# A change to a kernel

A Trainium2 kernel in Tile for eight cores. Each change is traced through the code before it is run; then its result is given, and at the end why.

## The inputs

From the reference program:

~~~python
D_MODEL = 2048
BATCH = 1
SEQ = 256
DEPTH = 1
MIX_WIDTH = D_MODEL
ATTN_WIDTH = MIX_WIDTH // 2
SSM_WIDTH = MIX_WIDTH - ATTN_WIDTH
HEAD_DIM = 128
N_HEADS = ATTN_WIDTH // HEAD_DIM
DILATED_PATTERNS = ((128, 1), (512, 4), (2048, 16))
N_BUCKETS = 32
MAX_DISTANCE = 2048
SSM_GROUP = 16
N_SSM_GROUPS = SSM_WIDTH // SSM_GROUP
SSM_STATE = 64
D_FF = 5632
EPS = 1e-6
DT_MIN = 0.001
DT_MAX = 0.1
NEG_INF = -1e30
kernel_name = 'hybrid_dilated_attn_s5_macaron'
~~~

## The kernel

This version passes the check below. Parts that the changes do not touch are left out, as marked.

~~~python
import math
from contextlib import ExitStack
import numpy as np
import concourse.bass as bass
from concourse import mybir
from concourse.masks import make_identity
BF = mybir.dt.bfloat16
F32 = mybir.dt.float32
F16 = mybir.dt.float16
ACT = mybir.ActivationFunctionType
OP = mybir.AluOpType
AX = mybir.AxisListType
GROUPS = [list(range(8))]
EPS = 1e-6
P = 128
def input_shard_spec():
# ... lines 17 to 21 left out
    for n in ("mix_norm", "ffn2_norm", "rel_bias", "ssm_d", "glu_b", "ssm_log_dt"):
        spec[n] = (None, a)
    for n in ("ssm_lambda_re", "ssm_lambda_im"):
        spec[n] = (None, a, None)
    for n in ("ssm_b_re", "ssm_b_im", "ssm_c_re", "ssm_c_im"):
        spec[n] = (None, a, None, None)
    return spec
def _bias_rows():
    d = 255 - np.arange(384)
    dist = np.maximum(d, 0)
    df = np.maximum(dist, 16).astype(np.float32)
    large = 16 + (np.log(df / np.float32(16)) / np.float32(math.log(2048 / 16)) * np.float32(16)).astype(np.int32)
    bucket = np.where(dist < 16, dist, np.minimum(large, 31))
    cnt = (dist <= 128).astype(np.int32) + (dist % 4 == 0) + (dist % 16 == 0)
    valid = (d >= 0) & (cnt > 0)
    rows = np.zeros((33, 384), np.float32)
    rows[bucket, np.arange(384)] = valid
    rows[32] = np.where(valid, np.log(np.maximum(cnt, 1)), -1e30)
    return rows
def kernel(tc, ins, outs):
    nc = tc.nc
    out = outs[0]
    with ExitStack() as es:
        cst = es.enter_context(tc.sbuf_pool(name="cst", bufs=1))
        wp = es.enter_context(tc.sbuf_pool(name="wp", bufs=1))
        ap_ = es.enter_context(tc.sbuf_pool(name="act", bufs=1))
        tmp = es.enter_context(tc.sbuf_pool(name="tmp", bufs=2))
        ps = es.enter_context(tc.psum_pool(name="ps", bufs=6))
        pss = es.enter_context(tc.psum_pool(name="pss", bufs=2))
        dr = es.enter_context(tc.tile_pool(name="dr", bufs=1, space=bass.MemoryType.DRAM))
        def big():
            return ps.tile([P, 512], F32, name="big")
        def sml(shape=(P, 512), dt=F32):
            return pss.tile(list(shape), dt, name="sml")
        pid = nc.sync.partition_id()
        su = tc.sbuf_pool(name="setup", bufs=1)
        sup = su.__enter__()
        wq = []
        def wdma(dst, src, depth=3):
            i = nc.sync.dma_start(dst, src)
            if len(wq) >= depth:
                tc.add_manual_dep(i.ins, wq[-depth].ins.name,
                                  mybir.DependencyInfo(mybir.DependencyClass.Sync, mybir.DependencyReason.DATA),
                                  reason="load pacing")
            wq.append(i)
            return i
# ... lines 68 to 84 stand in the diff
                for g, nm in enumerate(("ffn1_w_gate", "ffn1_w_up")):
                    wdma(wgu1[:, k0:k0 + nk, g, c0:c1],
                         ins[nm][0, k0 * P:(k0 + nk) * P, c0:c1].rearrange("(k p) f -> p k f", p=P))
        def load_down(nm, first=None):
            w = wp.tile([P, 44, 256], BF, name="wd")
            full = ins[nm][0].rearrange("(r f) d -> r f d", f=704)
            for j in range(5):
                wdma(w[:, j * 8:(j + 1) * 8, :], full[:, j * P:(j + 1) * P, :].rearrange("r p d -> p r d"))
            tail = full[:, 640:704, :].rearrange("(i j) p d -> j p i d", j=2)
            for j in range(2):
                wdma(w[j * 64:(j + 1) * 64, 40:44, :], tail[j])
            return w
        wd1 = load_down("ffn1_w_down")
        xs = sup.tile([P, 2, 256], BF, name="xs")
        wdma(xs[:], ins["x"][0, :, bass.ds(pid * 256, 256)].rearrange("(t p) d -> p t d", p=P))
        win = wp.tile([P, 4, 16, P], BF, name="win")
        for s in (3, 0, 1, 2):
            for h in range(2):
                wdma(win[:, s, h * 8:(h + 1) * 8], ins["w_in"][0, h * 1024:(h + 1) * 1024, bass.ds(pid * P + s * 1024, P)]
                     .rearrange("(k p) f -> p k f", p=P))
        wglu = wp.tile([P, 8, P], BF, name="wglu")
        wdma(wglu[:], ins["glu_w"][0].rearrange("(k p) f -> p k f", p=P))
# ... lines 107 to 141 stand in the diff
        nc.vector.memset(onesf[:], 1.0)
        ssq = cst.tile([P, 4], F32, name="ssq")
        junk = wp.tile([P, 2048], BF, name="wtail")
        for h in range(2):
            nc.vector.scalar_tensor_tensor(junk[:, 0:1024], xn[:, 0, h * 1024:(h + 1) * 1024], 1.0,
                                           xn[:, 0, h * 1024:(h + 1) * 1024], OP.mult, OP.mult,
                                           accum_out=ssq[:, 2 * h:2 * h + 1])
            nc.scalar.activation(junk[:, 1024:2048], xn[:, 1, h * 1024:(h + 1) * 1024], ACT.Square,
                                 accum_out=ssq[:, 2 * h + 1:2 * h + 2])
        g1ps = sml((P, 16), BF)
        nc.tensor.transpose(g1ps[:], sm1[:], idb[0:16, 0:16])
        g1t = cst.tile([P, 16], F32, name="g1t")
        nc.scalar.activation(g1t[:], g1ps[:], ACT.Copy)
        xts = []
        for q in range(4):
            pt = ps.tile([P, 4, 256], BF, name="big")
            xts.append(pt)
            for kq in range(4):
                k = 4 * q + kq
                for t in range(2):
                    nc.tensor.transpose(pt[:, kq, t * P:(t + 1) * P], xn[:, t, k * P:(k + 1) * P], idb[:])
        def mean_eps(dst, src, n):
            nc.vector.tensor_scalar(dst, src, 1.0 / n, EPS, OP.mult, OP.add)
        def rsq(dst, src, n):
            nc.gpsimd.tensor_tensor(dst, src, mhalf[:, 0:n], OP.pow)
        def bcast(cols, name, copy_engine=None):
            b = sml((P, 256))
            for t in range(2):
                dg = tmp.tile([P, P], F32, name="dg")
                nc.vector.tensor_scalar(dg[:], idf[:], cols[:, t:t + 1], None, OP.mult)
                nc.tensor.matmul(b[:, t * P:(t + 1) * P], onesf[:], dg[:], start=True, stop=True)
            sb = ap_.tile([P, 256], F32, name=name)
            nc.vector.tensor_copy(sb[:], b[:])
            return sb
        ms1 = cst.tile([P, 2], F32, name="ms1")
        nc.vector.tensor_tensor(ms1[:], ssq[:, 0:2], ssq[:, 2:4], OP.add)
# ... lines 178 to 184 stand in the diff
        sbc = ap_.tile([P, 256], F32, name="sbc")
# ... lines 186 to 342 stand in the diff
                    for r in range(2):
                        nc.tensor.matmul(kps[:, j, i, :], em[:, 2 * j + r, i].rearrange("p g c -> p (g c)"),
                                         ctb[:, r, 32 * i:32 * i + 32], start=(r == 0), stop=(r == 1))
            for i in range(4):
                nc.vector.tensor_copy(ktf[32 * i:32 * i + 32, :, 32 * i:32 * i + 32], kps[:, :, i, :])
# ... lines 348 to 354 stand in the diff
        hidA, hidB, hidT = hid_buffers(F16)
        hg = [ap_.tile([P, 8, 256], F16, name=f"hg{d}") for d in range(2)]
        st1 = ap_.tile([P, 8, 2], F32, name="st1")
        st2 = ap_.tile([P, 8, 2], F32, name="st2")
        coll = es.enter_context(ExitStack())
        cc = coll.enter_context(tc.collective(
            replica_groups=GROUPS, shared_outs=[t[:] for t in (hidA, *hidB, hidT, *hg, st1)], sems=8))
        sems = list(cc.sems)
        def next_collective(tiles, n):
            nonlocal cc
            coll.close()
            cc = coll.enter_context(tc.collective(replica_groups=GROUPS, shared_outs=[t[:] for t in tiles], sems=n))
            sems[:] = list(cc.sems)
        def gather(dst, src, pat="R p f -> S p R f"):
            s = sems.pop(0)
            cc.remote_dma_broadcast_einops(dst, src, remote_sem=s, repeat=pat)
            cc.wait_inc(s, 16, acquire=[dst])
        def ffn_hidden(wgu, mov, korder, finish, dt, hA, hB, hT, hooks):
            wt_ = wp.tile([P, 2048], BF, name="wtail")
            wt = wt_[:].rearrange("p (k f) -> p k f", f=P)
            pA = [big() for _ in range(3)]
            for n, k in enumerate(korder):
                for j in range(3):
                    for g in range(2):
                        nc.tensor.matmul(pA[j][:, g * 256:(g + 1) * 256], wgu[:, k, g, j * P:(j + 1) * P], mov(k),
                                         start=(n == 0 and g == 0), stop=(n == 15), skip_group_check=True)
                hooks(n)
            hA_l = ap_.tile([P, 3, 256], dt, name="hAl")
# ... lines 383 to 391 stand in the diff
                    for n, k in enumerate(korder):
                        nc.tensor.matmul(pB[:, g * 256:(g + 1) * 256], wgu[:, k, g, (3 + j) * P:(4 + j) * P], mov(k),
                                         start=(n == 0), stop=(n == 15))
                hB_l = tmp.tile([P, 256], dt, name="hBl")
                finish(pB[:, 0:256], pB[:, 256:512], hB_l[:])
                gather(hB[j][:], hB_l[:])
                hooks(17 + j)
            pT = big()
            for n, k in enumerate(korder):
                nc.tensor.matmul(pT[:, 0:256], wt[:, k, :], mov(k), start=(n == 0), stop=(n == 15))
            hT_l = tmp.tile([P, 256], dt, name="hTl")
# ... lines 403 to 408 stand in the diff
                res += [(hB[j][:, r, :], (3 + j) * 8 + r) for r in range(8)]
            res += [(hT[:, 2 * i + 1, :], 40 + i) for i in range(4)]
            return res
        def finish1(pg, pu, dst, lo=0, hi=P):
            s1_ = tmp.tile([P, 256], F32, name="f2")
            nc.scalar.activation(s1_[lo:hi], pg, ACT.Silu)
# ... lines 415 to 421 stand in the diff
        for d in range(2):
            pt = sml((P, 256), BF)
            for t in range(2):
                nc.tensor.transpose(pt[:, t * P:(t + 1) * P], xs[:, t, d * P:(d + 1) * P], idb[:])
            nc.scalar.activation(xo[:, d, :], pt[:], ACT.Copy)
        su.__exit__(None, None, None)
        mix = es.enter_context(tc.sbuf_pool(name="mix", bufs=1, reuse_waits="tile"))
        warm = cst.tile([P, 1], F32, name="warm")
        def table(f):
            nc.scalar.activation(warm[:], mhalf[:, 0:1], f)
        table(ACT.Gelu_apprx_tanh)
        h1 = ap_.tile([P, 2, 256], F32, name="h1")
        kt = hid_tiles(hidA, hidB, hidT)
        def norm_send(h, gcol, dsts, stdst, tagn, dt, scale):
            sq = mix.tile([P, 2, 256], F32, name="sq")
            def half(d):
                hb = tmp.tile([P, 256], dt, name="hb")
                if scale is None:
                    nc.vector.tensor_scalar(hb[:], h[:, d, :], smt[:, gcol + d:gcol + d + 1], None, OP.mult)
                else:
                    nc.vector.scalar_tensor_tensor(hb[:], h[:, d, :], smt[:, gcol + d:gcol + d + 1], scale[:],
                                                   OP.mult, OP.mult)
                gather(dsts[d], hb[:])
                nc.scalar.activation(sq[:, d, :], h[:, d, :], ACT.Square)
            def stats():
                sp = sml((P, 2))
                for t in range(2):
                    for d in range(2):
                        nc.tensor.matmul(sp[:, t:t + 1], sq[:, d, t * P:(t + 1) * P], onesf[:, 0:1],
                                         start=(d == 0), stop=(d == 1))
                sl = cst.tile([P, 2], F32, name="sl" + tagn)
                nc.vector.tensor_copy(sl[:], sp[:])
                gather(stdst[:], sl[:])
                ss = cst.tile([P, 2], F32, name="ss" + tagn)
                nc.vector.tensor_reduce(ss[:], stdst[:].rearrange("p r t -> p t r"), AX.X, OP.add)
                ms = cst.tile([P, 2], F32, name="ms" + tagn)
                mean_eps(ms[:], ss[:], 2048.0)
                rs = cst.tile([P, 2], F32, name="rs" + tagn)
# ... lines 460 to 463 left out
        pD = [big() for _ in range(2)]
# ... lines 465 to 468 left out
        def down_done(d):
            nc.vector.scalar_tensor_tensor(h1[:, d, :], pD[d][:, 0:256], 32.0, xo[:, d, :], OP.mult, OP.add)
# ... lines 471 to 478 left out
        def load_gu2(d, c0, c1):
            for r0 in (0, 4):
                for g, nm in enumerate(("ffn2_w_gate", "ffn2_w_up")):
                    wdma(wgu2[:].rearrange("p (r d) g f -> p r d g f", d=2)[:, r0:r0 + 4, d, g, c0:c1],
                         ins[nm][0].rearrange("(r d p) f -> p r d f", d=2, p=P)[:, r0:r0 + 4, d, c0:c1])
# ... lines 484 to 504 left out
        rsx = cst.tile([P, 2], F32, name="rsx")
# ... lines 506 to 509 left out
        rbm = bcast(rsx, "rb")
        us = mix.tile([P, 64, 4], BF, name="us")
        nc.vector.tensor_tensor(us[:].rearrange("p a b -> p (a b)"), pU[:, 0:256], rbm[:], OP.mult)
        em2 = cst.tile([P, 2], F32, name="em2")
        nc.vector.tensor_tensor(em2[:], msm[:], s2e[:], OP.mult)
        mix3 = ap_.tile([P, 3, 8, 256], BF, name="hidA")
        yall, gyall, atall = (mix3[:, i] for i in range(3))
        next_collective([mix3], 3)
        proj(0, 1)
        pX = big()
        X4 = pX[:].rearrange("p (r i k) -> p r i k", r=2, i=4)
        for i in range(4):
            for r in range(2):
                for t in range(4):
                    nc.tensor.matmul(X4[:, r, i, :], ptz[:, i, 2 * (3 - t) + r, :], us[:, :, t],
                                     start=(t == 0), stop=(t == 3))
        pY = big()
        Y3 = pY[:, 0:256].rearrange("p (k t) -> p k t", t=4)
        for t in range(4):
            nc.tensor.matmul(Y3[:, :, t:4], ktz[:, t, :], us[:, :, 0:4 - t], start=(t == 0), stop=False, skip_group_check=True)
        proj(1, 1)
        sqk = mix.tile([P, 512], F32, name="sqk")
        nc.scalar.activation(sqk[:], pQK[:], ACT.Square)
        qs = mix.tile([P, 256], F32, name="qs")
        ks = mix.tile([P, 256], F32, name="ks")
        nc.scalar.activation(qs[:], pQK[:, 0:256], ACT.Copy, scale=smt[:, 4:5])
        proj(2, 1)
        sp4 = sml((P, 4))
        for c in range(4):
            nc.tensor.matmul(sp4[:, c:c + 1], sqk[:, c * P:(c + 1) * P], onesf[:, 0:1], start=True, stop=True)
        vs = mix.tile([P, 2, P], BF, name="vs")
        for t in range(2):
            nc.scalar.activation(vs[:, t], pV[:, t * P:(t + 1) * P], ACT.Copy, scale=rsx[:, t:t + 1])
        m1 = mix.tile([P, 2, 256], F32, name="m1")
        m2 = mix.tile([P, 2, 256], F32, name="m2")
# ... lines 545 to 552 stand in the diff
        rqk = cst.tile([P, 4], F32, name="rqk")
        for s in range(2):
            nc.vector.scalar_tensor_tensor(rqk[:, 2 * s:2 * s + 2], sp4[:, 2 * s:2 * s + 2], 1.0 / P, em2[:], OP.mult, OP.add)
        rqk2 = cst.tile([P, 4], F32, name="rqk2")
# ... lines 557 to 564 stand in the diff
        rkb = sml((P, 256))
        for t in range(2):
            dg = tmp.tile([P, P], F32, name="dg")
            nc.scalar.activation(dg[:], idf[:], ACT.Copy, scale=rqk2[:, 2 + t:3 + t])
            nc.tensor.matmul(rkb[:, t * P:(t + 1) * P], onesf[:], dg[:], start=True, stop=True)
        ksg = mix.tile([P, 256], F32, name="ksg")
        nc.scalar.activation(ksg[:], pQK[:, 256:512], ACT.Copy, scale=smt[:, 5:6])
        nc.vector.tensor_tensor(ks[:], ksg[:], rkb[:], OP.mult)
# ... lines 573 to 579 stand in the diff
        gather(yall, yg[:])
        table(ACT.Exp)
        pO = big()
        sm_l, pbs = [], []
        for t in range(2):
            n = (t + 1) * P
            pS = big()
            nc.tensor.matmul(pS[:, 0:n], qs[:, t * P:(t + 1) * P], ks[:, 0:n], start=True, stop=True)
            lg = mix.tile([P, 256], F32, name=f"lg{t}")
            nc.vector.scalar_tensor_tensor(lg[:, 0:n], pS[:, 0:n], rq[:, t:t + 1], bias[:, 256 - n:256], OP.mult, OP.add)
            nm = cst.tile([P, 1], F32, name=f"nm{t}")
            nc.vector.tensor_reduce(nm[:], lg[:, 0:n], AX.X, OP.max, negate=True)
            pe = mix.tile([P, 256], F32, name=f"pe{t}")
            sm_ = cst.tile([P, 1], F32, name=f"sme{t}")
            nc.scalar.activation(pe[:, 0:n], lg[:, 0:n], ACT.Exp, bias=nm[:], accum_out=sm_[:])
            sm_l.append(sm_)
            pbs.append(pe)
        hb_ = cst.tile([P, 1], F32, name="hbias")
        nc.vector.tensor_scalar(hb_[:], smt[:, 7:8], 0.5, None, OP.mult)
        yh = mix.tile([P, 256], F32, name="yh")
        for t in range(2):
            n = (t + 1) * P
            nc.vector.reciprocal(sm_l[t][:], sm_l[t][:])
            pb = mix.tile([P, 256], BF, name=f"pb{t}")
            nc.vector.tensor_scalar(pb[:, 0:n], pbs[t][:, 0:n], sm_l[t][:], None, OP.mult)
            tp = sml((P, 256), BF)
            for b in range(t + 1):
                nc.tensor.transpose(tp[:, b * P:(b + 1) * P], pb[:, b * P:(b + 1) * P], idb[:])
            pt_ = mix.tile([P, 256], BF, name=f"pt{t}")
            nc.scalar.activation(pt_[:, 0:n], tp[:, 0:n], ACT.Copy)
            for b in range(t + 1):
                nc.tensor.matmul(pO[:, t * P:(t + 1) * P], vs[:, b], pt_[:, b * P:(b + 1) * P], start=(b == 0), stop=(b == t))
        nc.vector.tensor_scalar(yh[:], yg[:], 0.5, None, OP.mult)
        at = mix.tile([P, 256], BF, name="at")
        nc.scalar.activation(at[:], pO[:, 0:256], ACT.Copy)
# ... lines 615 to 619 left out
        nc.scalar.activation(tg[:], pG[:, 0:256], ACT.Tanh, bias=hb_[:], scale=0.5)
        gy = mix.tile([P, 256], BF, name="gy")
        nc.vector.scalar_tensor_tensor(gy[:], tg[:], 1.0, yh[:], OP.add, OP.mult)
        gather(gyall, gy[:])
        table(ACT.Silu)
        xnr = ap_.tile([P, 2, 8, 256], BF, name="xn")
        h2g = [xnr[:, d] for d in range(2)]
        next_collective([xnr, st2], 3)
        h2 = ap_.tile([P, 2, 256], F32, name="h2")
        half2, stats2 = norm_send(h2, 2, h2g, st2, "b", BF, None)
        pW = [big() for _ in range(2)]
        def proj_out(src, base, d):
            for r in range(8):
                nc.tensor.matmul(pW[d][:, 0:256], wout[:, base + r, d * P:(d + 1) * P], src[:, r, :],
# ... lines 634 to 636 left out
        for d in range(2):
            proj_out(gyall, 8, d)
            nc.vector.tensor_tensor(h2[:, d, :], pW[d][:, 0:256], h1[:, d, :], OP.add)
            half2(d)
        hidA2, hidB2, hidT2 = hid_buffers(BF)
        xgr = ap_.tile([P, 2, 8, 256], BF, name="xg")
# ... lines 643 to 645 left out
        def hooks2(n):
            nonlocal rs2, rb2, hrs
            if n == 3:
                _, rs2 = stats2()
                hrs = cst.tile([P, 2], F32, name="hrs")
                nc.vector.tensor_scalar(hrs[:], rs2[:], 0.5, None, OP.mult)
                next_collective([hidA2, *hidB2, hidT2, xgr], 7)
            if n == 9:
                rb2 = bcast(rs2, "rb")
        def finish2(pg, pu, dst, lo=0, hi=P):
            t1_ = tmp.tile([P, 256], F32, name="f1")
            nc.vector.tensor_tensor(t1_[0:hi - lo], pg, rb2[0:hi - lo], OP.mult)
            s1_ = tmp.tile([P, 256], F32, name="f2")
# ... lines 659 to 661 left out
        h2n = ap_.tile([P, 2, 256], F32, name="xo")
        for t in range(2):
            pt = sml((P, 256))
            for d in range(2):
                nc.tensor.transpose(pt[:, d * P:(d + 1) * P], h2[:, d, t * P:(t + 1) * P], idf[:])
            nc.scalar.activation(h2n[:, t, :], pt[:], ACT.Copy)
        kt2 = hid_tiles(hidA2, hidB2, hidT2)
        pF = [big() for _ in range(2)]
# ... lines 670 to 673 left out
        def down2_done(t):
            ob = tmp.tile([P, 256], BF, name="ob")
            nc.vector.scalar_tensor_tensor(ob[:], pF[t][:, 0:256], hrs[:, t:t + 1], h2n[:, t, :], OP.mult, OP.add)
# ... lines 677 to 684 left out
~~~

## The check

Each version is built for the chip and then run in the instruction-level simulator with its race detector on. The run must end, and the outputs must be finite and agree with the reference within bounds. A version can fail by a data race, a semaphore race, a deadlock, NaN or inf, wrong values, a read of memory that it has not written, or a refusal by the build. The simulator fills memory that was never written with NaN and refuses most reads of bytes that still belong to an earlier tile. Tile gives a tile its slot at its first write; tiles of one tag take their slots in the order in which the code first writes them, while other ready work may be reordered; a deadlock over slots is found when the kernel is built.

## Change 1, to the kernel above

~~~diff
--- before.py
+++ after.py
@@ -68,17 +68,38 @@
         order = es.enter_context(tc.manual_schedule(engines={
             mybir.EngineType.PE, mybir.EngineType.DVE, mybir.EngineType.Activation, mybir.EngineType.Pool,
             mybir.EngineType.SP}))
-        sm1 = sup.tile([16, P], BF, name="sm1")
-        nc.scalar.dma_start(sm1[:], ins["ffn1_norm"][0].rearrange("(k p) -> k p", p=P))
         xn = ap_.tile([P, 2, 2048], BF, name="xn")
         for h in range(2):
             for t in range(2):
                 nc.sync.dma_start(xn[:, t, h * 1024:(h + 1) * 1024],
                                   ins["x"][0, t * P:(t + 1) * P, h * 1024:(h + 1) * 1024])
+        sm1 = sup.tile([16, P], BF, name="sm1")
+        sm = sup.tile([16, P], BF, name="sm")
+        ldr = sup.tile([4, 2], BF, name="ldr")
+        braw = sup.tile([P, 2, 4, 16], BF, name="braw")
+        craw = sup.tile([P, 2, 64], BF, name="craw")
+        par = (np.arange(P)[:, None] // 16) % 2 == (np.arange(P)[None, :] // 64)
+        steps = np.concatenate([np.arange(1, 5), 4 * np.arange(1, 65)])
+        cns_d = nc.inline_tensor(np.concatenate([np.tile(steps[None], (P, 1)), par], 1).astype(np.float32), name="cnst")
+        cns = sup.tile([P, 196], F32, name="cns")
+        rows_d = nc.inline_tensor(_bias_rows(), name="biasrows")
+        rows = sup.tile([33, 384], F32, name="rows")
+        relb = sup.tile([32, 1], BF, name="relb")
+        nc.scalar.dma_start(sm1[:], ins["ffn1_norm"][0].rearrange("(k p) -> k p", p=P))
+        nc.scalar.dma_start(sm[8:12, :], ins["ssm_lambda_re"][0].rearrange("(i g) p -> i (g p)", g=2))
+        nc.scalar.dma_start(sm[12:16, :], ins["ssm_lambda_im"][0].rearrange("(i g) p -> i (g p)", g=2))
+        nc.scalar.dma_start(ldr[:], ins["ssm_log_dt"][0].rearrange("(i g) -> i g", g=2))
         idf = cst.tile([P, P], F32, name="idf")
         make_identity(nc, idf[:])
         mhalf = cst.tile([P, 8], F32, name="mhalf")
         nc.gpsimd.memset(mhalf[:], -0.5)
+        nc.gpsimd.dma_start(cns[:], cns_d[:])
+        nc.gpsimd.dma_start(sm[0:2, :], ins["mix_norm"][0].rearrange("(k p) -> k p", p=P))
+        nc.gpsimd.dma_start(sm[2:4, :], ins["ffn2_norm"][0].rearrange("(k p) -> k p", p=P))
+        nc.gpsimd.dma_start(sm[4:5, :], ins["q_norm"][0:1, :])
+        nc.gpsimd.dma_start(sm[5:6, :], ins["k_norm"][0:1, :])
+        nc.gpsimd.dma_start(sm[6:7, :], ins["ssm_d"][0:1, :])
+        nc.gpsimd.dma_start(sm[7:8, :], ins["glu_b"][0:1, :])
         wgu1 = wp.tile([P, 16, 2, 704], BF, name="wgu")
         for (c0, c1, nk) in ((0, 384, 4), (384, 704, 4)):
             for k0 in range(0, 16, nk):
@@ -107,35 +128,6 @@
         wout = wp.tile([P, 16, 256], BF, name="wout")
         for h in range(2):
             wdma(wout[:, h * 8:(h + 1) * 8], ins["w_out"][0, h * 1024:(h + 1) * 1024, :].rearrange("(k p) f -> p k f", p=P))
-        sm = sup.tile([32, P], BF, name="sm")
-        ldt = sup.tile([32, 2], BF, name="ldt")
-        nc.gpsimd.dma_start(sm[0:2, :], ins["mix_norm"][0].rearrange("(k p) -> k p", p=P))
-        nc.gpsimd.dma_start(sm[2:4, :], ins["ffn2_norm"][0].rearrange("(k p) -> k p", p=P))
-        nc.gpsimd.dma_start(sm[4:5, :], ins["q_norm"][0:1, :])
-        nc.gpsimd.dma_start(sm[5:6, :], ins["k_norm"][0:1, :])
-        nc.gpsimd.dma_start(sm[6:7, :], ins["ssm_d"][0:1, :])
-        nc.gpsimd.dma_start(sm[7:8, :], ins["glu_b"][0:1, :])
-        nc.gpsimd.dma_start(sm[8:12, :], ins["ssm_lambda_re"][0].rearrange("(i g) p -> i (g p)", g=2))
-        nc.gpsimd.dma_start(sm[12:16, :], ins["ssm_lambda_im"][0].rearrange("(i g) p -> i (g p)", g=2))
-        ldr = sup.tile([4, 2], BF, name="ldr")
-        nc.gpsimd.dma_start(ldr[:], ins["ssm_log_dt"][0].rearrange("(i g) -> i g", g=2))
-        braw = sup.tile([P, 2, 4, 16], BF, name="braw")
-        craw = sup.tile([P, 2, 64], BF, name="craw")
-        for r, (bn, cn) in enumerate((("ssm_b_re", "ssm_c_re"), ("ssm_b_im", "ssm_c_im"))):
-            nc.gpsimd.dma_start(braw[:, r], ins[bn][0].rearrange("(i g) p c -> (g p) i c", g=2))
-            nc.gpsimd.dma_start(craw[:, r], ins[cn][0].rearrange("g c p -> (g c) p"))
-        par = (np.arange(P)[:, None] // 16) % 2 == (np.arange(P)[None, :] // 64)
-        par_d = nc.inline_tensor(par.astype(np.float32), name="parmask")
-        parm = sup.tile([P, 2, 64], F32, name="parm")
-        nc.gpsimd.dma_start(parm[:], par_d[:].rearrange("a (b c) -> a b c", b=2))
-        kk_d = nc.inline_tensor(np.tile(np.arange(1, 65, dtype=np.float32)[None], (P, 1)), name="kkrow")
-        kk = sup.tile([P, 64], F32, name="kk")
-        nc.gpsimd.dma_start(kk[:], kk_d[:])
-        rows_d = nc.inline_tensor(_bias_rows(), name="biasrows")
-        rows = sup.tile([33, 384], F32, name="rows")
-        nc.gpsimd.dma_start(rows[:], rows_d[:])
-        relb = sup.tile([32, 1], BF, name="relb")
-        nc.gpsimd.dma_start(relb[:], ins["rel_bias"][:, :])
         idb = cst.tile([P, P], BF, name="idb")
         nc.vector.tensor_copy(idb[:], idf[:])
         onesf = cst.tile([P, P], F32, name="onesf")
@@ -178,7 +170,26 @@
         mean_eps(ms1[:], ms1[:], 2048.0)
         rs1 = cst.tile([P, 2], F32, name="rs1")
         rsq(rs1[:], ms1[:], 2)
-        rb1 = bcast(rs1, "rb1")
+        b1 = sml((P, 256))
+        for t in range(2):
+            dg = tmp.tile([P, P], F32, name="dg")
+            nc.vector.tensor_scalar(dg[:], idf[:], rs1[:, t:t + 1], None, OP.mult)
+            nc.tensor.matmul(b1[:, t * P:(t + 1) * P], onesf[:], dg[:], start=True, stop=True)
+        rb1 = ap_.tile([P, 256], F32, name="rb1")
+        nc.scalar.activation(rb1[:], b1[:], ACT.Copy)
+        for r, (bn, cn) in enumerate((("ssm_b_re", "ssm_c_re"), ("ssm_b_im", "ssm_c_im"))):
+            nc.scalar.dma_start(braw[:, r], ins[bn][0].rearrange("(i g) p c -> (g p) i c", g=2))
+            nc.scalar.dma_start(craw[:, r], ins[cn][0].rearrange("g c p -> (g c) p"))
+        nc.scalar.dma_start(rows[:], rows_d[:])
+        nc.scalar.dma_start(relb[:], ins["rel_bias"][:, :])
+        em = sup.tile([P, 8, 4, 2, 16], BF, name="em")
+        nc.gpsimd.memset(em[:], 0.0)
+        ktf = sup.tile([P, 4, P], F32, name="ktf")
+        nc.gpsimd.memset(ktf[:], 0.0)
+        ptz = cst.tile([P, 4, 8, P], BF, name="ptz")
+        nc.gpsimd.memset(ptz[:], 0.0)
+        xin = cst.tile([P, 2, 4, 64], BF, name="xin")
+        nc.gpsimd.memset(xin[:, :, :, 0:1], 0.0)
         xg = ap_.tile([P, 16, 256], F16, name="xg")
         for k in range(16):
             nc.vector.scalar_tensor_tensor(xg[:, k, :], xts[k // 4][:, k % 4, :], g1t[:, k:k + 1], rb1[:], OP.mult, OP.mult)
@@ -186,157 +197,140 @@
         scol = cst.tile([P, 2], F32, name="scol")
         sinv = cst.tile([P, 2], F32, name="sinv")
         s2e = cst.tile([P, 2], F32, name="s2e")
-        smt = ptz = gz = ktz = cos2 = sinf = nsin = rt = xin = bias = None
+        c4 = lambda t: t.rearrange("p (a b) -> p a b", b=64)
+        smt = gz = ktz = cos2 = sinf = nsin = rt = bias = None
         def setup():
-            nonlocal smt, ptz, gz, ktz, cos2, sinf, nsin, rt, xin, bias
+            nonlocal smt, gz, ktz, cos2, sinf, nsin, rt, bias
             G = nc.vector
-            s4 = lambda n: sup.tile([P, 4], F32, name=n)
-            TWO_PI_PARTS = (6.28125, 0.0019350051879882812, 3.019916050561733e-07)
+            s4 = lambda n, *sh: sup.tile([P, *sh, 4], F32, name=n)
             MAGIC = 12582912.0
-            def sincos(ang, sh, tag):
-                mk = lambda n: (cst if (tag, n) == ("tb", "si") else sup).tile([P] + list(sh), F32, name=tag + n)
-                n_, r_, t_ = mk("n"), mk("r"), mk("t")
-                G.tensor_scalar(n_[:], ang, 1.0 / (2 * math.pi), None, OP.mult)
-                G.tensor_scalar(n_[:], n_[:], MAGIC, None, OP.add)
+            C1 = 6.28125
+            C2 = 2 * math.pi - C1
+            def reduce_angle(ang, r_, n_):
+                G.tensor_scalar(n_[:], ang, 1.0 / (2 * math.pi), MAGIC, OP.mult, OP.add)
                 G.tensor_scalar(n_[:], n_[:], MAGIC, None, OP.subtract)
-                src = ang
-                for c in TWO_PI_PARTS:
-                    G.tensor_scalar(t_[:], n_[:], c, None, OP.mult)
-                    G.tensor_tensor(r_[:], src, t_[:], OP.subtract)
-                    src = r_[:]
+                G.scalar_tensor_tensor(r_[:], n_[:], -C1, ang, OP.mult, OP.add)
+                G.scalar_tensor_tensor(r_[:], n_[:], -C2, r_[:], OP.mult, OP.add)
                 G.tensor_scalar(r_[:], r_[:], 3.1415925, -3.1415925, OP.min, OP.max)
-                si, co = mk("si"), mk("co")
-                nc.scalar.activation(si[:], r_[:], ACT.Sin)
-                nc.vector.scalar_tensor_tensor(t_[:], r_[:], -1.0, r_[:], OP.mult, OP.max)
-                G.tensor_scalar(t_[:], t_[:], -1.0, math.pi / 2, OP.mult, OP.add)
-                nc.scalar.activation(co[:], t_[:], ACT.Sin)
-                return si, co, r_
-            smps = sml((P, 16), BF)
-            nc.tensor.transpose(smps[:], sm[0:16, :], idb[0:16, 0:16])
-            smt = cst.tile([P, 16], F32, name="smt")
+            smps = sml((P, 20), BF)
+            nc.tensor.transpose(smps[:, 0:16], sm[0:16, :], idb[0:16, 0:16])
+            ldx = sup.tile([4, 2, 64], BF, name="ldx")
+            nc.vector.tensor_copy(ldx[:], ldr[:].unsqueeze(2).to_broadcast([4, 2, 64]))
+            nc.tensor.transpose(smps[:, 16:20], ldx[:].rearrange("a b c -> a (b c)"), idb[0:4, 0:4])
+            smt = cst.tile([P, 20], F32, name="smt")
             nc.vector.tensor_copy(smt[:], smps[:])
             lre, lim = smt[:, 8:12], smt[:, 12:16]
-            ldx = sup.tile([4, 2, 64], BF, name="ldx")
-            nc.vector.tensor_copy(ldx[:], ldr[:].unsqueeze(2).to_broadcast([4, 2, 64]))
-            ldps = sml((P, 4), BF)
-            nc.tensor.transpose(ldps[:], ldx[:].rearrange("a b c -> a (b c)"), idb[0:4, 0:4])
             dt = s4("dt")
-            nc.scalar.activation(dt[:], ldps[:], ACT.Exp)
+            nc.scalar.activation(dt[:], smt[:, 16:20], ACT.Exp)
+            hpi = sup.tile([P, 1], F32, name="hpi")
+            nc.vector.memset(hpi[:], math.pi / 2)
             nc.vector.tensor_scalar(sbc[:], rb1[:], 1.0, 0.0625, OP.min, OP.mult)
             nc.vector.tensor_scalar(scol[:], rs1[:], 1.0, 0.0625, OP.min, OP.mult)
             nc.vector.tensor_tensor(sinv[:], ms1[:], rs1[:], OP.mult)
+            lsq = sup.tile([P, 2, 4], F32, name="lsq")
+            nc.vector.tensor_tensor(lsq[:].rearrange("p a b -> p (a b)"), smt[:, 8:16], smt[:, 8:16], OP.mult)
+            th, ad, rlq = s4("th"), s4("ad"), s4("rlq")
+            G.tensor_tensor(th[:], lim, dt[:], OP.mult)
+            G.tensor_tensor(ad[:], lre, dt[:], OP.mult)
+            G.tensor_tensor(rlq[:], lsq[:, 0], lsq[:, 1], OP.add)
+            thn, thr = s4("thn"), s4("thr")
+            adj = sup.tile([P, 4, 4], F32, name="adj")
+            bj = lambda c: c.unsqueeze(1).to_broadcast([P, 4, 4])
+            G.tensor_tensor(adj[:], bj(ad[:]), cns[:, 0:4].unsqueeze(2).to_broadcast([P, 4, 4]), OP.mult)
+            mag = sup.tile([P, 4, 4], F32, name="mag")
+            nc.scalar.activation(mag[:], adj[:], ACT.Exp)
+            reduce_angle(th[:], thr, thn)
+            nc.vector.reciprocal(rlq[:], rlq[:])
             nc.vector.tensor_scalar(sinv[:], sinv[:], 1.0, 16.0, OP.max, OP.mult)
             nc.vector.scalar_tensor_tensor(s2e[:], scol[:], EPS, scol[:], OP.mult, OP.mult)
-            th, ad = s4("th"), s4("ad")
-            G.tensor_tensor(ad[:], lre, dt[:], OP.mult)
-            G.tensor_tensor(th[:], lim, dt[:], OP.mult)
-            mag, r4 = s4("mag"), s4("r4")
-            nc.scalar.activation(mag[:], ad[:], ACT.Exp)
-            nc.scalar.activation(r4[:], ad[:], ACT.Exp, scale=4.0)
-            si1, co1, thr = sincos(th[:], [4], "sc")
+            ang = sup.tile([P, 4, 68], F32, name="ang")
+            an = sup.tile([P, 4, 68], F32, name="an")
+            ar_ = sup.tile([P, 4, 68], F32, name="ar")
+            G.tensor_tensor(ang[:], cns[:, 0:68].unsqueeze(1).to_broadcast([P, 4, 68]),
+                            thr[:].unsqueeze(2).to_broadcast([P, 4, 68]), OP.mult)
+            reduce_angle(ang[:], ar_, an)
+            si = cst.tile([P, 4, 68], F32, name="si")
+            co = sup.tile([P, 4, 68], F32, name="co")
+            nc.scalar.activation(si[:], ar_[:], ACT.Sin)
+            G.scalar_tensor_tensor(an[:], ar_[:], -1.0, ar_[:], OP.mult, OP.max)
+            nc.scalar.activation(co[:], an[:], ACT.Sin, bias=hpi[:], scale=-1.0)
             pw = sup.tile([P, 5, 2, 4], F32, name="pw")
-            G.tensor_tensor(pw[:, 1, 0], mag[:], co1[:], OP.mult)
-            G.tensor_tensor(pw[:, 1, 1], mag[:], si1[:], OP.mult)
-            def cmul(dr_, di_, ar, ai, br, bi, t1, t2):
-                G.tensor_tensor(t1, ar, br, OP.mult)
-                G.tensor_tensor(t2, ai, bi, OP.mult)
-                G.tensor_tensor(dr_, t1, t2, OP.subtract)
-                G.tensor_tensor(t1, ar, bi, OP.mult)
-                G.tensor_tensor(t2, ai, br, OP.mult)
-                G.tensor_tensor(di_, t1, t2, OP.add)
-            t1, t2 = s4("t1"), s4("t2")
-            for j in (2, 3, 4):
-                cmul(pw[:, j, 0], pw[:, j, 1], pw[:, 1, 0], pw[:, 1, 1], pw[:, j - 1, 0], pw[:, j - 1, 1], t1[:], t2[:])
-            zr, lq, cfr, cfi = s4("zr"), s4("lq"), s4("cfr"), s4("cfi")
+            nc.vector.memset(pw[:, 0, 0], 1.0)
+            nc.vector.memset(pw[:, 0, 1], 0.0)
+            G.tensor_tensor(pw[:, 1:5, 1], mag[:], si[:, :, 0:4].rearrange("p i j -> p j i"), OP.mult)
+            G.tensor_tensor(pw[:, 1:5, 0], mag[:], co[:, :, 0:4].rearrange("p i j -> p j i"), OP.mult)
+            zr, cf, t1, t2 = s4("zr"), s4("cf", 2), s4("t1", 2), s4("t2", 2)
+            zi = pw[:, 1, 1]
+            G.tensor_tensor(t1[:, 1], zi, lre, OP.mult)
+            G.tensor_tensor(t2[:, 0], zi, lim, OP.mult)
             G.tensor_scalar(zr[:], pw[:, 1, 0], 1.0, None, OP.subtract)
-            zi = pw[:, 1, 1]
-            G.tensor_tensor(t1[:], lre, lre, OP.mult)
-            G.tensor_tensor(t2[:], lim, lim, OP.mult)
-            G.tensor_tensor(lq[:], t1[:], t2[:], OP.add)
-            nc.vector.reciprocal(lq[:], lq[:])
-            G.tensor_tensor(t1[:], zr[:], lre, OP.mult)
-            G.tensor_tensor(t2[:], zi, lim, OP.mult)
+            G.tensor_tensor(t1[:, 0], zr[:], lre, OP.mult)
+            G.scalar_tensor_tensor(t2[:, 1], zr[:], -1.0, lim, OP.mult, OP.mult)
             G.tensor_tensor(t1[:], t1[:], t2[:], OP.add)
-            G.tensor_tensor(cfr[:], t1[:], lq[:], OP.mult)
-            G.tensor_tensor(t1[:], zi, lre, OP.mult)
-            G.tensor_tensor(t2[:], zr[:], lim, OP.mult)
-            G.tensor_tensor(t1[:], t1[:], t2[:], OP.subtract)
-            G.tensor_tensor(cfi[:], t1[:], lq[:], OP.mult)
-            ee = sup.tile([P, 4, 2, 4, 16], F32, name="ee")
-            e1, e2 = sup.tile([P, 4, 16], F32, name="e1"), sup.tile([P, 4, 16], F32, name="e2")
-            bc = lambda c: c.unsqueeze(2).to_broadcast([P, 4, 16])
-            cmul(ee[:, 0, 0], ee[:, 0, 1], bc(cfr[:]), bc(cfi[:]), braw[:, 0], braw[:, 1], e1[:], e2[:])
-            for j in (1, 2, 3):
-                cmul(ee[:, j, 0], ee[:, j, 1], bc(pw[:, 1, 0]), bc(pw[:, 1, 1]), ee[:, j - 1, 0], ee[:, j - 1, 1], e1[:], e2[:])
-            em = sup.tile([P, 8, 4, 2, 16], BF, name="em")
-            nc.gpsimd.memset(em[:], 0.0)
-            for h in range(2):
-                G.tensor_copy(em[h * 64:(h + 1) * 64, :, :, h, :],
-                              ee[h * 64:(h + 1) * 64].rearrange("p a b i c -> p (a b) i c"))
-            ang = sup.tile([P, 4, 64], F32, name="ang")
-            th4 = s4("th4")
-            G.tensor_scalar(th4[:], thr[:], 4.0, None, OP.mult)
-            G.tensor_tensor(ang[:], kk[:].unsqueeze(1).to_broadcast([P, 4, 64]),
-                            th4[:].unsqueeze(2).to_broadcast([P, 4, 64]), OP.mult)
-            siT, coT, _ = sincos(ang[:], [4, 64], "tb")
-            cos2 = cst.tile([P, 2, 256], F32, name="cos2")
+            G.tensor_tensor(cf[:], t1[:], rlq[:].unsqueeze(1).to_broadcast([P, 2, 4]), OP.mult)
+            pr, pi = pw[:, 0:4, 0], pw[:, 0:4, 1]
+            q1, q2 = sup.tile([P, 2, 4, 4], F32, name="q1"), sup.tile([P, 2, 4, 4], F32, name="q2")
+            G.tensor_tensor(q1[:, 0], pr, bj(cf[:, 0]), OP.mult)
+            G.scalar_tensor_tensor(q2[:, 0], pi, -1.0, bj(cf[:, 1]), OP.mult, OP.mult)
+            G.tensor_tensor(q1[:, 1], pr, bj(cf[:, 1]), OP.mult)
+            G.tensor_tensor(q2[:, 1], pi, bj(cf[:, 0]), OP.mult)
+            pc = sup.tile([P, 2, 4, 4], F32, name="pc")
+            G.tensor_tensor(pc[:], q1[:], q2[:], OP.add)
+            w4 = lambda a: a.unsqueeze(3).to_broadcast([P, 4, 4, 16])
+            b4 = lambda r: braw[:, r].unsqueeze(1).to_broadcast([P, 4, 4, 16])
+            e1 = [sup.tile([P, 4, 4, 16], F32, name=f"e1{r}") for r in range(2)]
+            e2 = [sup.tile([P, 4, 4, 16], F32, name=f"e2{r}") for r in range(2)]
+            G.tensor_tensor(e1[0][:], w4(pc[:, 0]), b4(0), OP.mult)
+            G.tensor_tensor(e2[0][:], w4(pc[:, 1]), b4(1), OP.mult)
+            G.tensor_tensor(e1[1][:], w4(pc[:, 0]), b4(1), OP.mult)
+            G.tensor_tensor(e2[1][:], w4(pc[:, 1]), b4(0), OP.mult)
+            em5 = em[:].rearrange("p (j r) i g c -> p j r i g c", r=2)
+            for r, op in ((0, OP.subtract), (1, OP.add)):
+                for h in range(2):
+                    sl = slice(h * 64, (h + 1) * 64)
+                    G.tensor_tensor(em5[sl, :, r, :, h, :], e1[r][sl], e2[r][sl], op)
+            cmk = sup.tile([P, 2, 2, 64], BF, name="cmk")
             for r in range(2):
-                G.tensor_copy(cos2[:, r], coT[:].rearrange("p a b -> p (a b)"))
-            sinf = siT[:].rearrange("p a b -> p (a b)")
-            nsin = cst.tile([P, 256], F32, name="nsin")
-            G.tensor_scalar(nsin[:], sinf, -1.0, None, OP.mult)
-            rt = cst.tile([P, 2, 4, 64], F32, name="rt")
-            for r in range(2):
-                G.tensor_copy(rt[:, r], r4[:].unsqueeze(2).to_broadcast([P, 4, 64]))
-            G.memset(rt[:, :, :, 0:1], 0.0)
-            xin = cst.tile([P, 2, 4, 64], BF, name="xin")
-            G.memset(xin[:, :, :, 0:1], 0.0)
+                G.tensor_tensor(cmk[:, r], craw[:, r].unsqueeze(1).to_broadcast([P, 2, 64]),
+                                cns[:, 68:196].rearrange("p (a b) -> p a b", a=2), OP.mult)
             yield 1
             rl = sup.tile([33, P], F32, name="rl")
             nc.vector.memset(rl[32:33, :], 1.0)
             nc.vector.tensor_copy(rl[0:32, :], relb[:].to_broadcast([32, P]))
+            cos2 = cst.tile([P, 2, 256], F32, name="cos2")
+            nc.scalar.activation(c4(cos2[:, 0]), co[:, :, 4:68], ACT.Copy)
+            nc.scalar.activation(c4(cos2[:, 1]), co[:, :, 4:68], ACT.Copy)
+            sinf = si[:, :, 4:68]
+            nsin = cst.tile([P, 4, 64], F32, name="nsin")
+            nc.scalar.activation(nsin[:], sinf, ACT.Copy, scale=-1.0)
+            rt = cst.tile([P, 2, 4, 64], F32, name="rt")
+            for r in range(2):
+                G.tensor_copy(rt[:, r], mag[:, 3, :].unsqueeze(2).to_broadcast([P, 4, 64]))
+            G.memset(rt[:, :, :, 0:1], 0.0)
+            yield 2
             bps = sml((P, 384))
             nc.tensor.matmul(bps[:], rl[:], rows[:], start=True, stop=True)
             bsb = sup.tile([P, 384], F32, name="bsb")
-            nc.vector.tensor_copy(bsb[:], bps[:])
+            nc.scalar.activation(bsb[:], bps[:], ACT.Copy)
             skew = dr.tile([1, P * 385], F32, name="skew")
-            nc.gpsimd.dma_start(skew[0].rearrange("(p l) -> p l", l=385)[:, 0:384], bsb[:])
+            nc.scalar.dma_start(skew[0].rearrange("(p l) -> p l", l=385)[:, 0:384], bsb[:])
             bias = cst.tile([P, 256], F32, name="bias")
-            nc.gpsimd.dma_start(bias[:], skew[0, 127:127 + P * 384].rearrange("(p l) -> p l", l=384)[:, 0:256])
-            yield 2
-            ptz = cst.tile([P, 4, 8, P], BF, name="ptz")
-            nc.gpsimd.memset(ptz[:], 0.0)
+            nc.scalar.dma_start(bias[:], skew[0, 127:127 + P * 384].rearrange("(p l) -> p l", l=384)[:, 0:256])
+            cps = sml((P, 2, P), BF)
+            for r in range(2):
+                nc.tensor.transpose(cps[:, r], cmk[:, r].rearrange("p a b -> p (a b)"), idb[:])
+            ctb = sup.tile([P, 2, P], BF, name="ctb")
+            ctf = sup.tile([P, 2, P], F32, name="ctf")
+            nc.vector.tensor_copy(ctb[:, 0], cps[:, 0])
+            nc.vector.tensor_scalar(ctb[:, 1], cps[:, 1], -1.0, None, OP.mult)
+            nc.vector.tensor_copy(ctf[:], cps[:])
+            yield 3
             eps_ = sml((P, 8, P), BF)
             for j in range(8):
                 nc.tensor.transpose(eps_[:, j, :], em[:, j].rearrange("p i g c -> p (i g c)"), idb[:])
             for i in range(4):
                 nc.vector.tensor_copy(ptz[32 * i:32 * i + 32, i], eps_[32 * i:32 * i + 32])
-            cmk = sup.tile([P, 2, 2, 64], BF, name="cmk")
-            ctb = sup.tile([P, 2, P], BF, name="ctb")
-            ctf = sup.tile([P, 2, P], F32, name="ctf")
-            cps = sml((P, 2, P), BF)
-            for r in range(2):
-                G.tensor_tensor(cmk[:, r], craw[:, r].unsqueeze(1).to_broadcast([P, 2, 64]), parm[:], OP.mult)
-                nc.tensor.transpose(cps[:, r], cmk[:, r].rearrange("p a b -> p (a b)"), idb[:])
-            nc.vector.tensor_copy(ctf[:], cps[:])
-            nc.vector.tensor_copy(ctb[:, 0], cps[:, 0])
-            nc.vector.tensor_scalar(ctb[:, 1], cps[:, 1], -1.0, None, OP.mult)
-            gz = cst.tile([P, 8, P], BF, name="gz")
-            g1, g2 = sup.tile([P, 4, 32], F32, name="g1"), sup.tile([P, 4, 32], F32, name="g2")
-            c3 = lambda r: ctf[:, r].rearrange("p (i c) -> p i c", i=4)
-            for t in range(4):
-                ar = pw[:, t + 1, 0].unsqueeze(2).to_broadcast([P, 4, 32])
-                ai = pw[:, t + 1, 1].unsqueeze(2).to_broadcast([P, 4, 32])
-                dg_ = lambda r: gz[:, 2 * t + r, :].rearrange("p (i x) -> p i x", x=32)
-                G.tensor_tensor(g1[:], c3(0), ar, OP.mult)
-                G.tensor_tensor(g2[:], c3(1), ai, OP.mult)
-                G.tensor_tensor(dg_(0), g1[:], g2[:], OP.subtract)
-                G.tensor_tensor(g1[:], c3(0), ai, OP.mult)
-                G.tensor_tensor(g2[:], c3(1), ar, OP.mult)
-                G.tensor_tensor(g1[:], g1[:], g2[:], OP.add)
-                G.tensor_scalar(dg_(1), g1[:], -1.0, None, OP.mult)
-            ktf = sup.tile([P, 4, P], F32, name="ktf")
-            nc.gpsimd.memset(ktf[:], 0.0)
+            yield 4
             kps = sml((32, 4, 4, 32))
             for j in range(4):
                 for i in range(4):
@@ -348,7 +342,18 @@
             ktz = cst.tile([P, 4, P], BF, name="ktz")
             nc.vector.scalar_tensor_tensor(ktz[:, 0, :], idf[:], smt[:, 6:7], ktf[:, 0, :], OP.mult, OP.add)
             nc.vector.tensor_copy(ktz[:, 1:4, :], ktf[:, 1:4, :])
-            yield 3
+            gz = cst.tile([P, 4, 2, P], BF, name="gz")
+            g1, g2 = sup.tile([P, 4, 4, 32], F32, name="g1"), sup.tile([P, 4, 4, 32], F32, name="g2")
+            c3 = lambda r: ctf[:, r].rearrange("p (i c) -> p i c", i=4).unsqueeze(1).to_broadcast([P, 4, 4, 32])
+            p3 = lambda r: pw[:, 1:5, r].unsqueeze(3).to_broadcast([P, 4, 4, 32])
+            gv = gz[:].rearrange("p t r (i x) -> p t r i x", x=32)
+            G.tensor_tensor(g1[:], c3(0), p3(0), OP.mult)
+            G.tensor_tensor(g2[:], c3(1), p3(1), OP.mult)
+            G.tensor_tensor(gv[:, :, 0], g1[:], g2[:], OP.subtract)
+            G.tensor_tensor(g1[:], c3(0), p3(1), OP.mult)
+            G.tensor_tensor(g2[:], c3(1), p3(0), OP.mult)
+            G.scalar_tensor_tensor(gv[:, :, 1], g1[:], -1.0, g2[:], OP.mult, OP.subtract)
+            yield 5
         def hid_buffers(dt):
             return (ap_.tile([P, 8, 3, 256], dt, name="hidA"), [ap_.tile([P, 8, 256], dt, name=f"hidB{j}") for j in range(2)],
                     ap_.tile([P, 9, 256], dt, name="hidT"))
@@ -383,9 +388,9 @@
             for j in range(3):
                 finish(pA[j][:, 0:256], pA[j][:, 256:512], hA_l[:, j, :])
             gather(hA[:], hA_l[:], "R p j f -> S p R j f")
-            hooks(16)
             for g in range(2):
                 nc.vector.tensor_copy(wt[:, :, g * 64:(g + 1) * 64], wgu[:, :, g, 640:704])
+            hooks(16)
             for j in range(2):
                 pB = big()
                 for g in range(2):
@@ -403,6 +408,7 @@
             finish(pT[0:64, 0:256], pT[64:128, 0:256], hT_l[64:128, :], 64, 128)
             gather(hT[0:64, 1:9, :], hT_l[64:128, :])
             gather(hT[64:128, 0:8, :], hT_l[64:128, :])
+            hooks(19)
         def hid_tiles(hA, hB, hT):
             res = [(hA[:, r, j, :], j * 8 + r) for j in range(3) for r in range(8)]
             for j in range(2):
@@ -415,7 +421,7 @@
             nc.vector.scalar_tensor_tensor(dst, pu, 1.0 / 64, s1_[lo:hi], OP.mult, OP.mult)
         gen = setup()
         def hooks1(n):
-            if n in (0, 16, 18):
+            if n == 9 or n >= 16:
                 next(gen)
         ffn_hidden(wgu1, lambda k: xg[:, k, :], list(range(16)), finish1, F16, hidA, hidB, hidT, hooks1)
         xo = ap_.tile([P, 2, 256], F32, name="xo")
@@ -545,8 +551,8 @@
         zz = mix.tile([P, 2, 256], F32, name="zz")
         X2 = pX[:].rearrange("p (r x) -> p r x", r=2)
         nc.vector.tensor_tensor(m1[:], X2, cos2[:], OP.mult)
-        nc.vector.tensor_tensor(m2[:, 0], X2[:, 1], sinf, OP.mult)
-        nc.vector.tensor_tensor(m2[:, 1], X2[:, 0], nsin[:], OP.mult)
+        nc.vector.tensor_tensor(c4(m2[:, 0]), c4(X2[:, 1]), sinf, OP.mult)
+        nc.vector.tensor_tensor(c4(m2[:, 1]), c4(X2[:, 0]), nsin[:], OP.mult)
         nc.vector.tensor_tensor(m1[:], m1[:], m2[:], OP.add)
         fl = lambda t: t[:].rearrange("p a b -> p (a b)")
         nc.vector.tensor_tensor_scan(fl(zz), rt[:].rearrange("p a b c -> p (a b c)"), fl(m1), 0.0, OP.mult, OP.add)
@@ -557,8 +563,8 @@
         rsq(rqk2[:], rqk[:], 4)
         rq = cst.tile([P, 2], F32, name="rq")
         nc.vector.tensor_tensor(m1[:], zz[:], cos2[:], OP.mult)
-        nc.vector.tensor_tensor(m2[:, 0], zz[:, 1], nsin[:], OP.mult)
-        nc.vector.tensor_tensor(m2[:, 1], zz[:, 0], sinf, OP.mult)
+        nc.vector.tensor_tensor(c4(m2[:, 0]), c4(zz[:, 1]), nsin[:], OP.mult)
+        nc.vector.tensor_tensor(c4(m2[:, 1]), c4(zz[:, 0]), sinf, OP.mult)
         v3 = lambda t: t[:].rearrange("p r (i k) -> p (r i) k", k=64)[:, :, 0:63]
         nc.vector.tensor_tensor(xin[:].rearrange("p r i k -> p (r i) k")[:, :, 1:64], v3(m1), v3(m2), OP.add)
         nc.vector.tensor_scalar(rq[:], rqk2[:, 0:2], 1.0 / math.sqrt(P), None, OP.mult)
@@ -573,7 +579,7 @@
         for t in range(4):
             for i in range(4):
                 for r in range(2):
-                    nc.tensor.matmul(Y3[32 * i:32 * i + 32, :, t], gz[:, 2 * t + r, 32 * i:32 * i + 32], xin[:, r, i, :],
+                    nc.tensor.matmul(Y3[32 * i:32 * i + 32, :, t], gz[:, t, r, 32 * i:32 * i + 32], xin[:, r, i, :],
                                      start=False, stop=(t == 3 and i == 3 and r == 1), skip_group_check=True)
         yg = mix.tile([P, 256], BF, name="yg")
         nc.scalar.activation(yg[:], pY[:, 0:256], ACT.Gelu_apprx_tanh)
~~~

### Trace

1. The hunks in diff order:
   - Head: `sm1` moves. `sm` becomes [16, P]. `cns` [P, 196] replaces `kk` and `parm`. Small loads split over the ACT and Pool queues.
   - The old load block is removed.
   - `rb1` is inlined, with PSUM tile `b1` (tag `sml`) copied by ACT. `braw`, `craw`, `rows` and `relb` load from ACT. `em`, `ktf`, `ptz` and `xin` are zeroed by Pool.
   - `setup` is rewritten with five yields; `smt` has 20 columns, and `si`, `nsin`, `gz` take new shapes.
   - `gz` is built after `ktz`.
   - `hooks(16)` moves below the `wt` copies, `hooks(19)` is added, and the condition becomes `n == 9 or n >= 16`.
   - The readers of `sinf`, `nsin` and `gz` follow the new shapes.

2. Does every part of the generator run? Calls come at n=9, 16, 17, 18 and 19, which is five `next` calls for `yield 1` to `yield 5`. `gz` and `ktz` are therefore traced before `su.__exit__`. `sbc` is first read by the finish after n=15, and n=9 writes it. `hooks2` tests only 3 and 9, so its extra call at 19 does nothing. All parts run.

3. Is `sm` fully written before `nc.tensor.transpose(smps[:, 0:16], sm[0:16, :], ...)`? Pool writes rows 0:2, 2:4, 4, 5, 6 and 7; ACT writes 8:12 and 12:16. That is all sixteen. `ldr` [4, 2] is widened into `ldx` [4, 128], whose transpose gives columns 16:20. Both bf16 outputs start on 4-byte boundaries with even counts (byte 32, 4 elements), so the word-pair rule for PE transposes in the Trainium skill's PSUM page is met. Closed.

4. Could moving loads from Pool to ACT demand a cast? The DMA page of the skill ties casts to SWDGE. `rows` takes an fp32 inline tensor into F32, which is no cast. `x`, the FFN weights and `ffn1_norm` already load without Pool into BF tiles, which points to bf16 inputs. The dtypes of `ssm_*` and `rel_bias` are not printed individually, so nothing shows a cast.

5. Constants: `steps` is 1..4 followed by 4, 8, ..., 256, giving 68 columns. `par` adds 128, total 196, so `cns[:, 68:196]` is the old mask. `ang` [P, 4, 68] is step times `thr`. Columns 0:4 feed powers 1 to 4, and 4:68 equal the old `kk * 4 * thr`. `mag[:, j, i]` is exp((j+1)·ad), so `mag[:, 3, :]` is the old `r4`. Values match.

6. Angle reduction has two parts instead of three. Here n is at most about 128 for the table, since |thr| ≤ 3.1416 times 256 over 2π. The product 128·6.28125 is exact in fp32 and C2 is about 0.0019353. The loss stays near the rounding of an angle of 804, about 3e-5. ACT computes `co` as Sin(π/2 − |r|) through `hpi`, which DVE sets earlier; Tile orders the read. The argument stays within ±π/2.

7. Complex algebra: `t1[:,0]+t2[:,0]` = zr·lre + zi·lim, and `t1[:,1]+t2[:,1]` = zi·lre − zr·lim. Both are the old numerators, times 1/|λ|² from `lsq`. `pc` is pw^j·cf with `pw[:, 0]` set to (1, 0), so j=0 gives cf and j=3 gives pw³·cf, as the old recurrence did. `e1[0]−e2[0]` and `e1[1]+e2[1]` are the real and imaginary parts. `em5` splits `(j r)`, so `em[:, 2*j+r, i]` reads the right block. `gv[:, :, 1]` is −g1−g2, as before. Signs hold.

8. Operand ranks: `w4` merges j and i; `b4` merges i and c; `c3` merges i and c; `p3` needs three free dims. The `em5` output needs j, i and c, also three. The half-tile writes start at partitions 0 and 64 in output and both inputs, so no two SBUF inputs start in different quadrants. Legal.

9. Who fills the zero areas? Pool zeroes all of `em`, `ptz` and `ktf`, plus column 0 of `xin`, before the DVE writes blocks. For `xin`, the later write covers k=1..63. No unwritten byte is read there. `pw[:, 0]` has two memsets; `rl` row 32 and rows 0:32 are both written.

10. Can in-order engines and two `sml` slots lock? The order is `g1ps`(0), `b1`(1), `smps`(0), `bps`(1), `cps`(0), `eps_`(1), `kps`(0). `smps` needs ACT's `g1t` copy; `bps` needs `rb1`; `cps` needs the DVE copy to `smt`; `eps_` needs ACT's `bsb`; `kps` needs `ctf`. Each release is traced before its next claimant. At n=9 PE waits on `ldx` from DVE, and DVE there waits only on loads and `xg`, not on the open `pA` groups. `cmk` waits for `craw`, issued from ACT after `rb1`, which precedes it. No cycle.

11. The skew pair moves to ACT: `bsb` is copied, written to `skew`, then read as `bias`. Issue order on a queue does not order the two DMAs, per the skill's DMA page. Both name the DRAM tile `skew`, so Tile adds the completion wait, across any queue. Element 127+p·384+j is p·385+(127−p+j), column 0 to 382, all inside the written 384.

12. Tile lifetimes past `sup`: `sinf` is a view of `si` in `cst`; `cos2`, `nsin`, `rt`, `gz`, `ptz`, `ktz`, `xin` and `smt` are also in `cst`. `co`, `mag` and `pw` are read only inside `setup`. The readers reshape with `c4` to [P, 4, 64], and X2 and `zz` are ordered (i k), so elements line up. `gz[:, t, r, ...]` equals the old `2*t+r`.

13. Space in bytes: `wp` 98304, visible `act` 60544, `tmp` 9216, `cst` about 21850. New `sup` is about 26500 against about 22500 before, while `mix`, which follows it, shows 23040 without `tg`. The new total is about 216400, above 208 KiB (212992). The version before, however, already totals about 212900 without `tg` and the other unseen tiles of the left-out lines; a separate `tg` would put it above that figure. The exact builder limit and `tg`'s tag are not printed, so the sum cannot decide; it remains the open risk.

14. Moving `hooks(16)` below the `wt` copies only makes DVE fill `wt` earlier; `pT` still reads it after. The remaining edits change no semaphore; `gather` calls keep their number, 3+2+2 in count as before.

15. Forecast: the arithmetic, writers, slots and ordering all close. The riskiest new access is the `skew` read issued from ACT, closed by the dependency on the tile in `nc.scalar.dma_start(bias[:], skew[0, ...])`. The larger `sup` pool leaves a chance of refusal by the build; passing is the more likely result.

Verdict before the run: it passes the check (chance of passing: 70 in 100).

### Result

The version was refused by the build.

~~~text
ValueError: Not enough space for pool "setup" with 25.875 kb per partition, max_allocated=0 in MemoryType.SB. There was 22.40625 kb per partition left
Pool allocated at kernel.py:70
~~~

## Trying a fix

The build refuses pool "setup": 25.875 kb asked, 22.40625 kb left, so 26496 bytes against 22944. Step 13 left this sum open. The printed `sup` tiles, rounded to 32 bytes, give exactly 26496; the rewrite's `e1`, `e2`, `g1` and `g2` take 8192 of it. The change also grew `cst` by 96: `smt` 64 to 96, `si` 1024 to 1088. Before it, 23040 was left, exactly the printed `mix` tiles, which would now be refused next. Unless other pools shrink more, a repair must free 3552 in `setup` and return the 96. `e1` and `e2` are dead once `em` is filled, before `g1` and `g2` are written, so sharing those slots frees 4096 without undoing a batched operation. The four extra `smt` columns serve only `dt`, and the four extra `si` columns only `pw`.

~~~diff
--- before.py
+++ after.py
@@ -218,9 +218,9 @@
             nc.vector.tensor_copy(ldx[:], ldr[:].unsqueeze(2).to_broadcast([4, 2, 64]))
             nc.tensor.transpose(smps[:, 16:20], ldx[:].rearrange("a b c -> a (b c)"), idb[0:4, 0:4])
-            smt = cst.tile([P, 20], F32, name="smt")
-            nc.vector.tensor_copy(smt[:], smps[:])
+            smt = cst.tile([P, 16], F32, name="smt")
+            nc.vector.tensor_copy(smt[:], smps[:, 0:16])
             lre, lim = smt[:, 8:12], smt[:, 12:16]
             dt = s4("dt")
-            nc.scalar.activation(dt[:], smt[:, 16:20], ACT.Exp)
+            nc.scalar.activation(dt[:], smps[:, 16:20], ACT.Exp)
             hpi = sup.tile([P, 1], F32, name="hpi")
             nc.vector.memset(hpi[:], math.pi / 2)
@@ -250,7 +250,9 @@
                             thr[:].unsqueeze(2).to_broadcast([P, 4, 68]), OP.mult)
             reduce_angle(ang[:], ar_, an)
-            si = cst.tile([P, 4, 68], F32, name="si")
+            si1 = sup.tile([P, 4, 4], F32, name="si1")
+            si = cst.tile([P, 4, 64], F32, name="si")
             co = sup.tile([P, 4, 68], F32, name="co")
-            nc.scalar.activation(si[:], ar_[:], ACT.Sin)
+            nc.scalar.activation(si1[:], ar_[:, :, 0:4], ACT.Sin)
+            nc.scalar.activation(si[:], ar_[:, :, 4:68], ACT.Sin)
             G.scalar_tensor_tensor(an[:], ar_[:], -1.0, ar_[:], OP.mult, OP.max)
             nc.scalar.activation(co[:], an[:], ACT.Sin, bias=hpi[:], scale=-1.0)
@@ -258,5 +260,5 @@
             nc.vector.memset(pw[:, 0, 0], 1.0)
             nc.vector.memset(pw[:, 0, 1], 0.0)
-            G.tensor_tensor(pw[:, 1:5, 1], mag[:], si[:, :, 0:4].rearrange("p i j -> p j i"), OP.mult)
+            G.tensor_tensor(pw[:, 1:5, 1], mag[:], si1[:].rearrange("p i j -> p j i"), OP.mult)
             G.tensor_tensor(pw[:, 1:5, 0], mag[:], co[:, :, 0:4].rearrange("p i j -> p j i"), OP.mult)
             zr, cf, t1, t2 = s4("zr"), s4("cf", 2), s4("t1", 2), s4("t2", 2)
@@ -279,15 +281,15 @@
             w4 = lambda a: a.unsqueeze(3).to_broadcast([P, 4, 4, 16])
             b4 = lambda r: braw[:, r].unsqueeze(1).to_broadcast([P, 4, 4, 16])
-            e1 = [sup.tile([P, 4, 4, 16], F32, name=f"e1{r}") for r in range(2)]
-            e2 = [sup.tile([P, 4, 4, 16], F32, name=f"e2{r}") for r in range(2)]
-            G.tensor_tensor(e1[0][:], w4(pc[:, 0]), b4(0), OP.mult)
-            G.tensor_tensor(e2[0][:], w4(pc[:, 1]), b4(1), OP.mult)
-            G.tensor_tensor(e1[1][:], w4(pc[:, 0]), b4(1), OP.mult)
-            G.tensor_tensor(e2[1][:], w4(pc[:, 1]), b4(0), OP.mult)
+            e1 = sup.tile([P, 2, 4, 4, 16], F32, name="eg1")
+            e2 = sup.tile([P, 2, 4, 4, 16], F32, name="eg2")
+            G.tensor_tensor(e1[:, 0], w4(pc[:, 0]), b4(0), OP.mult)
+            G.tensor_tensor(e2[:, 0], w4(pc[:, 1]), b4(1), OP.mult)
+            G.tensor_tensor(e1[:, 1], w4(pc[:, 0]), b4(1), OP.mult)
+            G.tensor_tensor(e2[:, 1], w4(pc[:, 1]), b4(0), OP.mult)
             em5 = em[:].rearrange("p (j r) i g c -> p j r i g c", r=2)
             for r, op in ((0, OP.subtract), (1, OP.add)):
                 for h in range(2):
                     sl = slice(h * 64, (h + 1) * 64)
-                    G.tensor_tensor(em5[sl, :, r, :, h, :], e1[r][sl], e2[r][sl], op)
+                    G.tensor_tensor(em5[sl, :, r, :, h, :], e1[sl, r], e2[sl, r], op)
             cmk = sup.tile([P, 2, 2, 64], BF, name="cmk")
             for r in range(2):
@@ -301,5 +303,5 @@
             nc.scalar.activation(c4(cos2[:, 0]), co[:, :, 4:68], ACT.Copy)
             nc.scalar.activation(c4(cos2[:, 1]), co[:, :, 4:68], ACT.Copy)
-            sinf = si[:, :, 4:68]
+            sinf = si[:]
             nsin = cst.tile([P, 4, 64], F32, name="nsin")
             nc.scalar.activation(nsin[:], sinf, ACT.Copy, scale=-1.0)
@@ -344,5 +346,5 @@
             nc.vector.tensor_copy(ktz[:, 1:4, :], ktf[:, 1:4, :])
             gz = cst.tile([P, 4, 2, P], BF, name="gz")
-            g1, g2 = sup.tile([P, 4, 4, 32], F32, name="g1"), sup.tile([P, 4, 4, 32], F32, name="g2")
+            g1, g2 = sup.tile([P, 4, 4, 32], F32, name="eg1"), sup.tile([P, 4, 4, 32], F32, name="eg2")
             c3 = lambda r: ctf[:, r].rearrange("p (i c) -> p i c", i=4).unsqueeze(1).to_broadcast([P, 4, 4, 32])
             p3 = lambda r: pw[:, 1:5, r].unsqueeze(3).to_broadcast([P, 4, 4, 32])
~~~

`setup` becomes 26496 + 64 for `si1` - 4096 = 22464 bytes, below the restored 23040. `mix` then fits with nothing to spare, as before the change. The shared slots pass from DVE reads to later DVE writes, so no wait turns back. `smps` gains an ACT reader, traced before `cps` claims its slot. The remaining risk is a fault in the new arithmetic or access patterns that the early refusal hid. Chance of passing: 76 in 100.

The patched version passed the check.

The run confirms that `setup` and what follows it now fit; the patched version was not run on a chip. The patch cures the fault and keeps the rewrite, but `g1` and `g2` now wait for the last reads of `e1` and `e2`, and one `Sin` call becomes two. The try asked for too much in saying that a repair must free 3552 in `setup` and return the 96: once the 96 are back, 23040 is left, and freeing 3456 is enough. No run tested the `smt` and `si` hunks alone.

## Why change 1 failed

The rule comes from the message: every tile of pool `"setup"` must fit in what the other open pools leave. With `bufs=1` each name keeps a slot of its own for the life of the pool, dead or not.

Before the change the same count gives 22304 bytes, so about 736 were free: `g1` and `g2` took 512 each, and `e1` and `e2` 256 each. The change added 4192 to the pool.

On a chip. The build refuses this version, so no program exists and nothing reaches a chip.

The trace in hindsight. Step 13 went wrong. It reached "The new total is about 216400, above 208 KiB (212992)", then set it aside because "the sum cannot decide". Its `sup` figure, about 26500, was right to a few bytes. Left-out tiles can only add, so an overrun of roughly 3400 should have decided for refusal.

The doubt came from the earlier total near 212900, which used `mix`, the larger of the two pools that take turns in that space. That version still fitted, with nothing to spare. The useful comparison was `setup` against `mix`: the old `setup` was 22304, not about 22500, and the new one exceeds the printed `mix` tiles by 3456.

Step 14's "3+2+2" is also no count from the code: `ffn_hidden` makes five `gather` calls from four printed lines, `norm_send` two by `half` and one by `stats`. Step 2's "`sbc` is first read by the finish" is not in the code either: `finish1` reads only `pg`, `pu` and its own `s1_`, and no printed line after `setup` names `sbc`. Neither bears on the refusal.

To carry over. When a rewrite widens tiles or gives them names of their own, add up the pool in bytes, each name times its `bufs`, and compare it with the room left. If the printed tiles alone pass the limit, unseen tiles cannot rescue the build.
